# A change to a kernel

A Trainium2 kernel in raw Bass. Each change is traced through the code before it is run; then its result is given, and at the end why.

## The inputs

From the reference program:

~~~python
D_MODEL = 1024
BATCH = 1
SEQ = 1024
DEPTH = 1
MEM_LEN = 256
MLA_HEADS = 8
QK_NOPE_DIM = 64
QK_ROPE_DIM = 32
V_HEAD_DIM = 64
Q_LORA_RANK = 384
KV_LORA_RANK = 256
MLA_OUT = MLA_HEADS * V_HEAD_DIM
CONV_GROUPS = 8
CONV_DIM = 512
CONV_WIDTH = 3
GROUP_DIM = 64
MIX_WIDTH = MLA_OUT + CONV_DIM
IN_PROJ_COLS = Q_LORA_RANK + KV_LORA_RANK + QK_ROPE_DIM + 3 * CONV_DIM
ROPE_THETA = 10000.0
Q_BLOCK = 128
X_HEADS = 4
X_HEAD_DIM = D_MODEL // X_HEADS
PEER_HEADS = 8
PEER_KEYS = 128
PEER_EXPERTS = PEER_KEYS * PEER_KEYS
PEER_QDIM = 128
PEER_TOPK = 16
PEER_BLOCK = 128
EPS = 1e-6
kernel_name = 'hybrid_mla_shortconv_memxattn_peer'
_drawn_inputs = setup_inputs
def setup_inputs(seed: int = 0) -> dict:
    key = jax.random.key(seed)
    ks = iter(jax.random.split(key, 32))
    f32 = jnp.float32
    def nrm(shape, scale):
        return jax.random.normal(next(ks), shape, f32) * scale
    def gain(shape):
        return 1.0 + 0.02 * jax.random.normal(next(ks), shape, f32)
    L = DEPTH
    x = jax.random.normal(next(ks), (BATCH, SEQ, D_MODEL), f32)
    mem = jax.random.normal(next(ks), (BATCH, MEM_LEN, D_MODEL), f32)
    offs = jax.random.randint(next(ks), (BATCH, 1), 0, 1024, dtype=jnp.int32)
    positions = offs + jnp.arange(SEQ, dtype=jnp.int32)[None, :]
    return {
        'x': x,
        'mem': mem,
        'positions': positions,
        'g_mix': gain((L, D_MODEL)),
        'w_in': nrm((L, D_MODEL, IN_PROJ_COLS), D_MODEL ** -0.5),
        'g_q': gain((L, Q_LORA_RANK)),
        'w_uq': nrm((L, Q_LORA_RANK, MLA_HEADS * (QK_NOPE_DIM + QK_ROPE_DIM)), Q_LORA_RANK ** -0.5),
        'g_kv': gain((L, KV_LORA_RANK)),
        'w_ukv': nrm((L, KV_LORA_RANK, MLA_HEADS * (QK_NOPE_DIM + V_HEAD_DIM)), KV_LORA_RANK ** -0.5),
        'conv_w': nrm((L, CONV_WIDTH, CONV_DIM), CONV_WIDTH ** -0.5),
        'g_out': gain((L, MIX_WIDTH)),
        'w_o': nrm((L, MIX_WIDTH, D_MODEL), MIX_WIDTH ** -0.5),
        'g_x': gain((L, D_MODEL)),
        'g_mem': gain((L, D_MODEL)),
        'w_xq': nrm((L, D_MODEL, D_MODEL), D_MODEL ** -0.5),
        'w_xkv': nrm((L, D_MODEL, 2 * D_MODEL), D_MODEL ** -0.5),
        'w_xo': nrm((L, D_MODEL, D_MODEL), D_MODEL ** -0.5),
        'g_ffn': gain((L, D_MODEL)),
        'w_pq': nrm((L, D_MODEL, PEER_HEADS * PEER_QDIM), D_MODEL ** -0.5),
        'sub_keys': nrm((L, PEER_HEADS, 2, PEER_KEYS, PEER_QDIM // 2), (PEER_QDIM // 2) ** -0.5),
        'u_experts': nrm((L, PEER_EXPERTS, D_MODEL), D_MODEL ** -0.5),
        'v_experts': nrm((L, PEER_EXPERTS, D_MODEL), PEER_HEADS ** -0.5),
        'g_final': gain((D_MODEL,)),
    }
def setup_inputs(seed=0):
    import zlib
    import numpy as np
    out = dict(_drawn_inputs(seed))
    spreads = {}
    factors = {'g_q': 3.173, 'g_out': 2.716, 'g_x': 8.0, 'g_mem': 8.0, 'g_ffn': 22.886, 'g_final': 7.96}
    for name, (base, spread) in spreads.items():
        noise = np.random.default_rng([zlib.crc32(name.encode()), seed]).standard_normal(out[name].shape)
        drawn = base * np.exp(spread * noise) if base else spread * noise
        out[name] = __import__('jax').numpy.asarray(drawn.astype(out[name].dtype))
    for name, factor in factors.items():
        out[name] = (out[name] * factor).astype(out[name].dtype)
    return out
~~~

## The kernel

This version passes the check below. Parts that the changes do not touch are left out, as marked.

~~~python
import math
from contextlib import ExitStack
import concourse.bass as bass
from concourse import mybir
F32 = mybir.dt.float32
BF16 = mybir.dt.bfloat16
U32 = mybir.dt.uint32
I32 = mybir.dt.int32
ALU = mybir.AluOpType
ACT = mybir.ActivationFunctionType
AX_X = mybir.AxisListType.X
P = 128
SEQ = 1024
D = 1024
KT = D // P
BLOCKS = SEQ // P
MEM = 256
HEADS = 8
# ... lines 19 to 22 left out
QT, KVT = QRANK // P, KVRANK // P
# ... lines 24 to 27 left out
XHEADS, XDIM = 4, 256
# ... lines 29 to 37 left out
HALFC = 512
HB = 2
NG = BLOCKS // HB
GT = HB * P
HH = HB * HEADS
WRING = 4
HSLOTS = 3
WCHUNK = 2048
# ... lines 46 to 57 left out
PARTS_BEFORE = [sum(first < b for first, *_ in PARTS) for b in range(BLOCKS + 1)]
ROOM = {"x": 3, "xT": 1, "c": 3, "kr": 1, "gc": 3, "hx": 3, "gb": 3, "q": 1, "kv": 1, "qT": 1, "head": 1, "oT": 1,
        "wo": 3, "hT": 2, "xq": 2, "xs": 1, "pT": 2, "ox": 1, "cb": 2, "nT": 2, "pq": 3, "ps": 1}
FEWER = {"x": 3, "gc": 1, "hx": 1, "gb": 1, "wo": 1, "kr": 1, "hT": 1, "pT": 1, "oT": 1, "ps": 1}
FIRST_UNITS = 13
ROOMS = [dict((stage, 0) for stage in ROOM)] + [dict((stage, n - (FEWER.get(stage, 0) if g == 1 else 0)) for stage, n in ROOM.items()) for g in range(1, NG)]
STAGES = [("x", 1), ("xT", 2 * HB), ("c", 3), ("kr", 1), ("gc", 2), ("hx", 2), ("gb", 2), ("q", 2 * HB), ("kv", 2 * HB),
          ("qT", 2 * HB), ("head", HH + 4), ("oT", HB), ("wo", 2 * HB), ("hT", 1), ("xq", 2 * HB), ("xs", 2 * HB), ("pT", 1),
          ("ox", 2 * HB), ("cb", 2 * HB),
          ("nT", 1), ("pq", 4), ("ps", 2 * HB)]
HALVED = ("head", "wo", "pT", "cb", "nT", "pq", "ps")
# ... lines 69 to 86 left out
assert all(units_before_keys(g) > (2 * g - 2) * BLOCK_PAIRS + (KEEP_AT if g > 1 else 2 * KEEP_AT) for g in range(1, NG))
ROWS = SEQ * EXPERTS // P
OWNED = [n % ROWS_A_TURN < OWN and not (n // 2 in HALVED_PAIRS and n % 2) for n in range(ROWS)]
OWN_BEFORE = [sum(OWNED[:n]) for n in range(ROWS + 1)]
# ... lines 91 to 93 left out
G_MIX, G_Q, G_KV, G_OUT, G_X, G_MEM = 0, KT, KT + QT, KT + QT + KVT, 2 * KT + QT + KVT, 3 * KT + QT + KVT
G_COLS = 4 * KT + QT + KVT
# ... lines 96 to 107 left out
            + [(w["keys"], 0, PHEADS * PKEYS)]
            + [(w["w_pq"], c, WCHUNK) for c in range(2, 4)])
C_CQ, C_CKVR, C_CONV, C_UQ, C_UKV, C_HEAD, C_O, C_XQ, C_XK, C_XV, C_XO, C_PQ, C_KEYS = 0, 2, 4, 10, 12, 13, 16, 20, 24, 25, 26, 30, 32
CHUNKS = 35
# ... lines 112 to 125 stand in the diff
        jobs += [("m", "kv", 2 * part + i, "AD"[i]) for i in range(2)]
        if part == 0:
            jobs += [(0, "xT", i, "D") for i in range(2 * HB)]
    for g in range(NG):
# ... lines 130 to 150 left out
        if g == 0:
            for stage, at, who in (("wo", (0, 2), "D"), ("hT", (0, 1), "D"), ("xqb", (0, 1), "A"), ("xs", (0, 2), "A"), ("pT", (0, 1), "A"),
                                   ("oxb", (0, 1), "A"), ("cb", (0, 2), "D"), ("hT", (2, 3), "D"), ("nT", (0, 1), "A"),
# ... lines 154 to 158 left out
        add("wo", 2 * HB, "D")
        add("hT", 2 * HB, "D")
# ... lines 161 to 176 left out
def chunk_last_jobs():
    last = []
    for g in range(NG):
# ... lines 180 to 183 left out
        if g == 0:
            last += last[-4:-1]
            last += [("late", LATE_WO)] * 2 + [("late", LATE_WO + 1)] * 2
# ... lines 187 to 219 left out
def layer_kernel(nc, w, out):
    ctx = ExitStack()
    with ctx:
# ... lines 223 to 226 left out
        def sem(name):
            return ctx.enter_context(nc.semaphore(name))
# ... lines 229 to 239 left out
        ident = own("ident", [P, P])
        bones = own("bones", [P, P])
        mask = own("mask", [P, P])
        gcol = own("gcol", [P, G_COLS])
# ... lines 244 to 305 left out
        T = own("T", [P, KT, GT])
        ot = at("ot", t0, [P, HB, HALFC])
        vals_n = at("vals_n", t0 + 4, [P, HEADS, HB, VDIM])
        t0 = where[0]
        T2 = own("T2", [P, KT, GT])
        gcb = at("gcb", t0, [P, 4, GT])
        gsq = at("gsq", t0, [P, 4, GT])
        osq = at("osq", t0, [P, HB, HALFC])
# ... lines 314 to 336 left out
        xqs = at("xqs", r0, [P, 4, WCHUNK])
        values_0 = at("values_0", r0 + 32, [P, 3, WCHUNK])
        xkT = at("xkT", r0 + 56, [P, KT, MEM])
# ... lines 340 to 345 left out
        ps = ctx.enter_context(nc.psum_tensor("ps", [P, 8, HALFC], F32))
        acc = ps[:, 6:8, :].rearrange("p a c -> p (a c)")
        qk = (qk0, qk1)
        consts_in = sem("consts_in")
# ... lines 350 to 354 left out
        stream_set = sem("stream_set")
        w_in = [sem(f"w_in{i}") for i in range(WRING)]
        xk_in = [sem(f"xk_in{i}") for i in range(KEY_CHUNKS)]
# ... lines 358 to 363 stand in the diff
        pool_set = sem("pool_set")
        dve_set = sem("dve_set")
        angle_set = sem("angle_set")
        sincos_set = sem("sincos_set")
        bank_set = sem("bank_set")
        act_out = sem("act_out")
        dve_out = sem("dve_out")
# ... lines 371 to 418 left out
        def emptied(eng, part, stage, i):
            n = JOB[part, stage, i]
            eng.wait_ge(act_out if EMPTIER[n] == "A" else dve_out, COUNT[n])
# ... lines 422 to 430 left out
        def head_vals(g, hd):
            return wbuf[:, chunk_no(g, C_HEAD + 2) % WRING, hd % HRING * HALFC:(hd % HRING + 1) * HALFC]
        def chunk_in(eng, no):
            eng.wait_ge(w_in[no % WRING], CHUNK_IN[no])
        def first_xo(c, k):
            if c == 2:
                return (xo_2a, xo_2b)[k // 2][:, k % 2 * HALFC:(k % 2 + 1) * HALFC]
# ... lines 438 to 446 stand in the diff
            return values_0[:, hd - 1, :] if hd else xqT_0[:]
        def tokens(b):
            return slice(b * P, (b + 1) * P)
        def half_cols(half):
            return slice(half * HALFC, (half + 1) * HALFC)
# ... lines 452 to 456 left out
        def take(gen, n=1):
            for _ in range(n):
                if gen is not None:
                    next(gen, None)
# ... lines 461 to 464 left out
        def _(sp):
            def released(no):
# ... lines 467 to 469 left out
                elif last[0] == "late":
                    sp.wait_ge(late_set, last[1] + 1)
                elif last[0] == "score":
# ... lines 473 to 475 left out
            def load_chunk(no, src, cols):
                if no >= WRING:
                    released(no)
                sp.dma_start(wbuf[:, no % WRING, 0:cols], src).then_inc(w_in[no % WRING], 16)
            def load_head(g, hd):
# ... lines 481 to 483 left out
                else:
                    sp.wait_ge(score_set, g * HH + HB * (hd - HRING + 1))
# ... lines 486 to 488 left out
                else:
                    sp.wait_ge(weigh_set, g * HH + HB * (hd - HRING + 1))
                sp.dma_start(head_vals(g, hd)[:, 0:n * VDIM], vals_d[hd, :, 0:n, :].rearrange("p b d -> p (b d)"))\
                    .then_inc(val_in[hd % HRING], 16)
            def loads(g, first, last):
                for c, (src, k, cols) in list(enumerate(block_chunks(w)))[first:last]:
                    load_chunk(chunk_no(g, c), src[k], cols)
            def output_weights(c, hh):
                half, q = c // 2, c % 2
# ... lines 498 to 503 stand in the diff
                    for j in (3, 1, 2, 0):
                        if j == 0:
# ... lines 506 to 512 stand in the diff
                else:
                    loads(g, 0, C_HEAD)
                if g:
# ... lines 516 to 521 left out
                if g + 1 < NG:
                    emptied(sp, g, "kv", 2 * HB - 1)
                    sp.dma_start(vals_d[:, :, g * HB:(g + 1) * HB, :].rearrange("h p b d -> p h b d"), vals_n[:]).then_inc(vals_stored, 16)
                    emptied(sp, g, "kT", 2 * HB - 1)
                    sp.dma_start(keys_d[0:HEADS * QK, g * GT:(g + 1) * GT].rearrange("(h k) t -> k h t", k=QK), kT_n[:]).then_inc(keys_stored, 16)
                if g:
                    for hd in range(HRING, HEADS):
# ... lines 529 to 537 stand in the diff
                filled(sp, g, "oT", HB - 1)
                if g == 0:
                    sp.wait_ge(keys_stored, 16)
                    for c, first, second in ((0, xo_0[:, 0:D], xo_0[:, D:]), (1, xo_1[:, 0:D], xo_1[:, D:]),
# ... lines 542 to 549 stand in the diff
                        for hh in range(2):
                            sp.dma_start(w["cross_b"][c][:, hh * D:(hh + 1) * D].rearrange("p (t c) -> p t c", t=2),
                                         output_weights(c, hh)).then_inc(xo_stored, 16)
                sp.dma_start(g_ffn[:], w["g_ffn"].to_broadcast([P, D])).then_inc(gffn_in, 16)
# ... lines 554 to 568 left out
            for name, dst in (("gcol", gcol[:]), ("pos", posi[:])):
                sp.dma_start(dst, w[name]).then_inc(consts_in, 16)
            sp.dma_start(invf[:], w["inv_freq"].to_broadcast([P, HALF])).then_inc(consts_in, 16)
            sp.dma_start(memx[:], w["mem"].rearrange("(m p) d -> p m d", p=P)).then_inc(mem_in, 16)
            load_x(0, h, x_in)
            for n in range(KEY_CHUNKS):
                sp.dma_start(xqs[:, n, :], w["w_xkv"][n]).then_inc(xk_in[n], 16)
                if n == 1:
                    for k in range(TAPS):
                        sp.dma_start(convw[:, k, :], w["conv_w"][0, k * CONV:(k + 1) * CONV].rearrange("(m p) -> p m", p=P),
                                     allow_slow_non_contiguous=True).then_inc(taps_in, 16)
# ... lines 580 to 586 left out
        def _(pool):
# ... lines 588 to 592 left out
            made(pool.memset(ident[:], 0.0))
            made(pool.affine_select(out=ident[:], in_=ident[:], compare_op=ALU.not_equal, fill=1.0, base=0,
# ... lines 595 to 610 left out
            assert done[0] == POOL_CONSTS, done[0]
# ... lines 612 to 631 left out
        def _(act):
            def root(dst, src, width, times=1.0, bias=0):
                return act.activation(dst, src, ACT.Sqrt, bias=eps[:, bias:bias + 1], scale=times / width)
            def keep_h(b):
# ... lines 636 to 638 left out
                act.copy(acc_v[:, b % 2, :], h[:, b % HB, :]).then_inc(h_set, 1)
# ... lines 640 to 642 left out
            def row_work():
                for p in range(PAIRS + 5):
# ... lines 645 to 660 left out
                    elif at_pair == 4 and b:
                        act.wait_ge(out_set, b)
                        act.dma_start(out[(b - 1) * P:b * P, :], acc_v[:, (b - 1) % 2, :]).then_inc(out_stored[(b - 1) % 2], 16)
                    if p < PAIRS:
                        for r in range(2):
# ... lines 666 to 673 left out
                            if OWNED[n]:
# ... lines 675 to 678 left out
                                act.activation(diag[:, m % DIAGS, :], ident[:], ACT.Copy,
# ... lines 680 to 682 left out
                    yield
            def memory_keys():
                for part in range(KEY_PARTS):
                    filled(act, "m", "kv", 2 * part)
                    act.copy(xkT[:, 4 * part:4 * part + 2, :], bank("m", "kv", 2 * part).rearrange("p (k m) -> p k m", k=2))\
                        .then_inc(act_out, 1)
            def late_out(f):
# ... lines 690 to 697 stand in the diff
                act.wait_ge(x_in, 16 * (g + 1))
                for b in range(HB):
                    act.drain()
# ... lines 701 to 704 left out
            def front(g, work):
# ... lines 706 to 711 left out
                for i, (first, n) in enumerate(LATENTS):
# ... lines 713 to 716 left out
                    for m in range(n):
                        ins = act.activation(lat[:, first + m, :], two[:, m, :], ACT.Copy,
                                             scale=gcol[:, G_Q + first + m:G_Q + first + m + 1])
# ... lines 720 to 722 left out
                act.copy(krs[:].rearrange("p b r -> p (b r)"), bank(g, "kr", 0)[:, 0:HB * ROPE]).then_inc(act_out, 1)
                for i in range(2):
                    take(work, ROOMS[g]["gc"])
                    filled(act, g, "gc", i)
                    act.copy(gcb[:, 2 * i:2 * i + 2, :].rearrange("p m t -> p (m t)"), bank(g, "gc", i)).then_inc(act_out, 1)
# ... lines 728 to 732 left out
                for i in range(2):
                    take(work, ROOMS[g]["gb"])
                    emptied(act, g, "gb", i)
                    act.activation(gsq[:, 2 * i:2 * i + 2, :], T2[:, 4 + 2 * i:6 + 2 * i, :], ACT.Square).then_inc(gsq_set, 1)
                act.wait_ge(latr_set, g + 1)
                for b in range(HB + 1):
# ... lines 739 to 756 left out
                    if b == 1 and g:
                        act.drain()
                        act.copy(h[:], xs[:]).then_inc(stream_set, 1)
                        act.drain()
                    if b:
                        take(work, ROOMS[g]["qT"])
                        for s in range(2):
                            i = 2 * (b - 1) + s
                            filled(act, g, "qT", i)
                            act.copy(qT[:, 4 * s:4 * s + 4, tokens(b - 1)],
                                     bank(g, "qT", i)[0:QK, :].rearrange("p (h t) -> p h t", h=4)).then_inc(act_out, 1)
                        for s in range(2):
                            i = 2 * (b - 1) + s
                            filled(act, g, "kT", i)
                            act.copy(kT_n[:, 4 * s:4 * s + 4, tokens(b - 1)],
                                     bank(g, "kT", i)[0:QK, :].rearrange("p (h t) -> p h t", h=4)).then_inc(act_out, 1)
                        take(work, ROOMS[g]["qT"])
                def exps(i):
                    n = key_blocks(g, i) * P
                    act.wait_ge(max_set, g * HH + i + 1)
                    act.activation(probs[:, i % 3, 0:n], head_scores(i, n), ACT.Exp, bias=nmx[:, i % 4:i % 4 + 1],
                                   accum_out=rsum[:, i % HB, i // HB:i // HB + 1]).then_inc(prob_set, 1)
                def turned(i, part):
                    n, first = key_blocks(g, i) * P, part * HALFC
                    if first >= n:
                        return
                    j, m = g * HH + i, min(n - first, HALFC)
# ... lines 784 to 786 left out
                    act.copy(probT[:, i % 2, first:first + m], ps[:, 4, 0:m]).then_inc(pt_set, 1)
                def heads_out(half):
                    act.wait_ge(weigh_set, g * HH + 8 * half + 8)
                    act.wait_ge(yc_set, (g + 1) * 4)
                    src = ps[:, 5, :].rearrange("p (q b d) -> p b q d", q=4, b=HB)
                    cols = slice(4 * VDIM * half, 4 * VDIM * (half + 1))
                    act.copy(ot[:, :, cols].rearrange("p b (q d) -> p b q d", q=4), src)
                    act.activation(osq[:, :, cols].rearrange("p b (q d) -> p b q d", q=4), src, ACT.Square).then_inc(o_out, 1)
                for i in range(HH + 5):
                    if i < HH + 4:
# ... lines 797 to 799 left out
                    if 3 <= i < HH + 3:
                        turned(i - 3, 0)
                    if 1 <= i < HH + 1:
                        exps(i - 1)
                    if 3 <= i < HH + 3:
                        turned(i - 3, 1)
                    if g == 0 and i < HH + 4:
# ... lines 807 to 819 stand in the diff
                        act.wait_ge(late_dve, LATE_WO // 2 + 2)
                    else:
                        emptied(act, g, stage, HB + b)
                    act.drain()
                    act.activation(junk[:], h[:, b, :], ACT.Square, accum_out=ss[:, col + b:col + b + 1])
                def turned_out(stage, i, tile):
                    filled(act, g, stage, i)
                    act.copy(tile[:, 4 * (i % 2):4 * (i % 2) + 4, tokens(i // 2)],
                             bank(g, stage, i).rearrange("p (k t) -> p k t", k=4)).then_inc(act_out, 1)
                def cross_exps(i, before):
                    half, b = i // HB, i % HB
                    act.wait_ge(xmax_set, g * 2 * HB + before + 1)
                    for hh in range(2):
                        hd = 2 * half + hh
                        ins = act.activation(xprobs[:, b, hd * MEM:(hd + 1) * MEM],
                                             bank(g, "xs", i)[:, hh * MEM:(hh + 1) * MEM], ACT.Exp,
# ... lines 836 to 838 left out
                def features_out(stage, i):
                    filled(act, g, stage, i)
                    act.copy(T2[:, 2 * i:2 * i + 2, :].rearrange("p m t -> p (m t)"), bank(g, stage, i)).then_inc(act_out, 1)
                def block_out(stage, b, j):
                    filled(act, g, stage, 2 * b + j)
                    act.copy(T2[:, 4 * j:4 * j + 4, tokens(b)], bank(g, stage, 2 * b + j).rearrange("p (m t) -> p m t", m=4))\
                        .then_inc(act_out, 1)
                def scores_out(b, j):
                    for c in range(2):
# ... lines 848 to 850 left out
                        act.copy(choice[:, b, first:first + HALFC], bank(g, "ps", i)).then_inc(act_out, 1)
# ... lines 852 to 855 left out
                def block_queries_out(b):
                    filled(act, g, "pqb", b)
                    act.copy(T2[:, 0:4, tokens(b)], bank(g, "pqb", b).rearrange("p (m t) -> p m t", m=4)).then_inc(act_out, 1)
                if g == 0:
                    block_squares("wo", 0, 4, 12, XDIM, 2)
# ... lines 861 to 868 left out
                    block_squares("wo", 1, 4, 12, XDIM, 2)
# ... lines 870 to 874 left out
                    late_out(LATE_XQ)
# ... lines 876 to 904 left out
                root(std[:, 12:12 + HB], ss[:, 4:4 + HB], D, XDIM, 2).then_inc(root_set, 1)
# ... lines 906 to 955 left out
        def _(pe):
# ... lines 957 to 961 left out
            def turn(part, stage, i, src, tiles=4, rows=P):
                dst = open_bank(part, stage, i)
                for k in range(tiles):
                    tr = pe.transpose(dst[0:rows, k * P:(k + 1) * P], src(k), ident[:])
                tr.then_inc(bank_set, 1)
            def row_work():
                for n in range(-2, 2 * PAIRS):
                    if n >= 0 and OWNED[n]:
# ... lines 970 to 972 left out
                        if n == 0:
                            pe.wait_ge(late_act, LATE_WO // 2 + 1)
                            pe.wait_ge(late_dve, LATE_WO // 2 + 2)
# ... lines 976 to 988 left out
            def project(g, stage, i, c, src, b, step):
                dst = open_bank(g, stage, i)
                for q in range(2):
# ... lines 992 to 995 left out
                    for k in range(4):
                        mm = pe.matmul(dst, src[:, 4 * q + k, tokens(b)],
                                       first_xo(c + q - C_XO, k) if early(g, c) else chunk(chunk_no(g, c + q))[:, k * HALFC:(k + 1) * HALFC],
# ... lines 999 to 1014 left out
            def turn_x(g, i):
                pe.wait_ge(scaled_set, 2 + g * HB + i // 2 + 1)
                turn(g, "xT", i, lambda k: (xn if g else xs)[:, i // 2, (4 * (i % 2) + k) * P:(4 * (i % 2) + k + 1) * P])
            def memory_keys():
                for part in range(KEY_PARTS):
# ... lines 1020 to 1024 left out
                    for i in range(2):
                        dst = open_bank("m", "kv", 2 * part + i)
                        for ct in (2 * i, 2 * i + 1):
                            for k in range(KT):
                                first = k % 4 * HALFC + ct * P
                                mm = pe.matmul(dst[:, ct % 2 * MEM:(ct % 2 + 1) * MEM], xqs[:, 2 * part + k // 4, first:first + P],
                                               memT[:, k, :], start=(k == 0), stop=(k == KT - 1))
                        mm.then_inc(bank_set, 1)
            def late_work():
                for f in range(LATE_XW):
# ... lines 1035 to 1038 left out
                    if f >= 2:
                        pe.wait_ge(late_dve if f % 2 else late_act, 1)
                    for k in range(KT):
                        mm = pe.matmul(late_bank(f), memT[:, k, m * P:(m + 1) * P],
                                       values_chunk(2 * half + k // 4)[:, k % 4 * HALFC:(k % 4 + 1) * HALFC],
                                       start=(k == 0), stop=(k == KT - 1))
                        if k == KT - 1:
# ... lines 1046 to 1062 stand in the diff
                for half in range(2):
                    for q in range(2):
                        c = C_O + 2 * half + q
                        chunk_in(pe, chunk_no(0, c))
                        for k in range(4):
                            mm = pe.matmul(late_bank(LATE_WO + half), T2[:, 4 * q + k, tokens(1)],
                                           chunk(chunk_no(0, c))[:, k * HALFC:(k + 1) * HALFC],
                                           start=(q == 0 and k == 0), stop=(q == 1 and k == 3))
                            if q == 1 and k == 3:
                                mm.then_inc(late_set, 1)
                            yield
                emptied(pe, 0, "hT", 3)
                pe.wait_ge(late_dve, LATE_WO // 2 + 1)
                for m in range(4):
                    for q in range(2):
                        for k in range(4):
                            mm = pe.matmul(late_bank(LATE_XQ)[:, m * P:(m + 1) * P], xqs[:, q, k * HALFC + m * P:k * HALFC + (m + 1) * P],
                                           T[:, 4 * q + k, tokens(1)], start=(q == 0 and k == 0), stop=(q == 1 and k == 3))
                            if m == 3 and q == 1 and k == 3:
                                mm.then_inc(late_set, 1)
                        yield
            def front(g, work):
# ... lines 1085 to 1089 left out
                emptied(pe, g, "xT", 2 * HB - 1)
# ... lines 1091 to 1094 left out
                for b in range(HB):
                    for k in range(KT):
                        first = k % 4 * (KVRANK + ROPE) + KVRANK
                        mm = pe.matmul(dst[:, b * ROPE:(b + 1) * ROPE], T[:, k, tokens(b)],
                                       chunk(chunk_no(g, C_CKVR + k // 4))[:, first:first + ROPE],
                                       start=(k == 0), stop=(k == KT - 1))
                mm.then_inc(bank_set, 1)
                units(work, ROOMS[g]["kr"])
                for i in range(2):
                    features(g, "gc", i, [(C_CONV, (2 * i + m) * P, HALFC) for m in range(2)], spaced(work, ROOMS[g]["gc"], 16))
# ... lines 1105 to 1112 left out
                for stage, c in (("hx", C_CONV + 2), ("gb", C_CONV + 4)):
                    for i in range(2):
                        features(g, stage, i, [(c, (2 * i + m) * P, HALFC) for m in range(2)], spaced(work, ROOMS[g][stage], 16))
                emptied(pe, g, "c", 2)
                for b in range(HB + 1):
# ... lines 1118 to 1141 left out
                    if b:
                        pe.wait_ge(qk_set, g * HB + b)
                        tile = qk[(b - 1) % 2]
                        for s in range(2):
                            turn(g, "qT", 2 * (b - 1) + s, lambda k: tile[:, 4 * s + k, :], rows=QK)
                        units(work, ROOMS[g]["qT"])
                        for s in range(2):
                            turn(g, "kT", 2 * (b - 1) + s, lambda k: tile[:, HEADS + 4 * s + k, :], rows=QK)
                        units(work, ROOMS[g]["qT"])
                emptied(pe, g, "kT", 2 * HB - 1)
                def score(i):
# ... lines 1153 to 1157 left out
                    if i >= 2:
                        pe.wait_ge(prob_set, g * HH + i - 1)
                    old = g * GT
                    for c in range(0, old, HALFC):
                        m = min(HALFC, old - c)
# ... lines 1163 to 1166 left out
                    pe.matmul(dst[:, n - P:n], ident[:], mask[:], start=False, stop=True, skip_group_check=True)\
                        .then_inc(score_set, 1)
                def turn_probs(i, part):
                    j = g * HH + i
# ... lines 1171 to 1176 left out
                    for k in blocks:
                        tr = pe.transpose(ps[:, 4, k % 4 * P:(k % 4 + 1) * P], probs[:, i % 3, k * P:(k + 1) * P], ident[:])
                    tr.then_inc(turn_set, 1)
                def weigh(i):
# ... lines 1181 to 1184 left out
                    pe.wait_ge(pt_set, TURNS[g * HH + i + 1])
# ... lines 1186 to 1192 left out
                for i in range(HH + 4):
                    if i < HH:
                        score(i)
                    if 3 <= i < HH + 3:
                        turn_probs(i - 3, 0)
                    units(work, ROOMS[g]["head"])
                    if g == 0:
                        take(late, LATE_AT_TURN[i])
                    if i >= 4:
# ... lines 1202 to 1215 stand in the diff
                    emptied(pe, g, "oT", b)
                    project(g, "wo", i, C_O + 2 * half, T2, b, spaced(work, ROOMS[g]["wo"], 8))
                def turn_stream(i):
                    if g == 0 and i >= 2:
                        pe.wait_ge(late_dve, LATE_WO // 2 + 1 + i % 2)
                    elif g == 0:
# ... lines 1222 to 1235 stand in the diff
                            for k in range(4):
                                mm = pe.matmul(dst[:, m * P:(m + 1) * P], xqs[:, 2 * j + q, k * HALFC + m * P:k * HALFC + (m + 1) * P],
                                               T[:, 4 * q + k, tokens(b)], start=(q == 0 and k == 0), stop=(q == 1 and k == 3))
                    mm.then_inc(bank_set, 1)
                def cross_scores(i):
                    half, b = i // HB, i % HB
                    if g:
                        chunk_in(pe, chunk_no(g, C_XK))
                        emptied(pe, g, "xq", 2 * half + 1)
                        keys = chunk(chunk_no(g, C_XK)).rearrange("p (k m) -> p k m", k=KT)
                    else:
                        emptied(pe, "m", "kv", 2)
                        emptied(pe, "m", "kv", 3)
                        if i == 1:
                            pe.wait_ge(late_act, LATE_WO // 2 + 1)
                        else:
                            emptied(pe, g, "xqb", 2 * b + half)
                        keys = xkT
                    dst = open_bank(g, "xs", i)
                    for hh in range(2):
                        for dt in range(2):
                            n = 2 * (2 * half + hh) + dt
                            mm = pe.matmul(dst[:, hh * MEM:(hh + 1) * MEM], T2[:, n, tokens(b)], keys[:, n, :],
                                           start=(dt == 0), stop=(dt == 1))
                    mm.then_inc(bank_set, 1)
                def turn_cross(i):
                    pe.wait_ge(xprob_set, g * HB + i // 2 + 1)
                    turn(g, "pT", i, lambda k: xprobs[:, i // 2, (4 * (i % 2) + k) * P:(4 * (i % 2) + k + 1) * P])
                def cross_values(i):
                    chunk_in(pe, chunk_no(g, C_XV))
                    values = chunk(chunk_no(g, C_XV))
                    emptied(pe, g, "pT", 2 * HB - 1)
# ... lines 1268 to 1274 left out
                def block_cross_values(b, j):
                    emptied(pe, g, "pT", 2 * b + 1)
# ... lines 1277 to 1282 left out
                def cross_out(i, n_units):
                    half, b = i // HB, i % HB
                    if g:
                        emptied(pe, g, "ox", 2 * HB - 1)
                    else:
                        emptied(pe, g, "oxb", 2 * b + 1)
                    project(g, "cb", i, C_XO + 2 * half, T2, b, spaced(work, n_units, 8))
                def turn_normed(i):
                    bb = g * HB + i // 2
                    pe.wait_ge(hn_set, bb + 1)
                    turn(g, "nT", i, lambda k: hn[:, bb % 3, (4 * (i % 2) + k) * P:(4 * (i % 2) + k + 1) * P])
                def queries(i, n_units):
                    features(g, "pq", i, [(C_PQ + 3 * (i // 2), (2 * i + m) % 4 * P, HALFC) for m in range(2)],
# ... lines 1296 to 1407 left out
            late = late_work()
# ... lines 1409 to 1414 left out
        def _(dve):
# ... lines 1416 to 1547 left out
            def choices():
                for part in range(len(PARTS)):
                    yield from topk(part)
                    yield "part"
# ... lines 1552 to 1556 left out
            def row_work():
                for p in range(PAIRS + 5):
# ... lines 1559 to 1561 left out
                    elif at_pair < 28 and at_pair % 2:
# ... lines 1563 to 1567 left out
                    if p + 2 in PART_AT:
                        assert parts_done[0] > PART_AT[p + 2]
# ... lines 1570 to 1580 left out
                    yield
            def gains(first, tiles):
                return gcol[:, first:first + tiles].unsqueeze(2).to_broadcast([P, tiles, P])
# ... lines 1584 to 1599 left out
                    filled(dve, "m", "kv", 2 * part + 1)
                    dve.tensor_copy(xkT[:, 4 * part + 2:4 * part + 4, :], bank("m", "kv", 2 * part + 1).rearrange("p (k m) -> p k m", k=2))\
                        .then_inc(dve_out, 1)
            def late_out(f):
# ... lines 1604 to 1614 stand in the diff
                if g and stage == "wo" and i == 0:
                    dve.wait_ge(stream_set, g)
                dve.tensor_tensor(h[:, b, half_cols(half)], h[:, b, half_cols(half)], bank(g, stage, i), ALU.add)\
                    .then_inc(dve_out, 1)
            def front(g, work):
# ... lines 1620 to 1631 left out
                emptied(dve, g, "ss", 0)
                dve.reciprocal(rinv[:, 4:4 + 2 * HB], std[:, 4:4 + 2 * HB]).then_inc(latr_set, 1)
                dve.tensor_copy(z[:, :, 0:2], zt[:])
                for i in range(2):
                    take(work, ROOMS[g]["hx"])
                    filled(dve, g, "hx", i)
                    emptied(dve, g, "gc", i)
# ... lines 1639 to 1658 left out
                def turned_pairs(b):
                    tile = qk[b % 2]
                    emptied(dve, g, "kr", 0)
                    dve.tensor_copy(tile[:, HEADS:, NOPE:], krs[:, b, :].unsqueeze(1).to_broadcast([P, HEADS, ROPE]))
                    emptied(dve, g, "kv", 2 * b + 1)
# ... lines 1664 to 1675 left out
                def group_roots(b):
                    emptied(dve, g, "gss", b)
# ... lines 1678 to 1680 left out
                    for m in range(2 * b, 2 * b + 2):
                        dve.scalar_tensor_tensor(out=T2[:, 4 + m, :], in0=T2[:, 4 + m, :],
                                                 scalar=gcol[:, G_OUT + 4 + m:G_OUT + 5 + m], in1=gsq[:, m, :],
# ... lines 1684 to 1693 left out
                def biggest(i):
                    n = key_blocks(g, i) * P
                    dve.wait_ge(score_set, g * HH + i + 1)
                    dve.tensor_reduce(nmx[:, i % 4:i % 4 + 1], head_scores(i, n), AX_X, ALU.max, negate=True).then_inc(max_set, 1)
                for i in range(HH + 4):
                    take(work, ROOMS[g]["head"])
                    if i < HH:
                        biggest(i)
                    if g == 0:
# ... lines 1703 to 1708 stand in the diff
                dve.tensor_tensor(ostd[:], rsum[:], rsum[:], ALU.mult)
# ... lines 1710 to 1717 stand in the diff
                dve.reciprocal(orin[:], orin[:])
                dve.drain()
                for b in range(HB):
                    o3 = ot[:, b, :].rearrange("p (h d) -> p h d", h=HEADS)
# ... lines 1722 to 1735 stand in the diff
                    if i == 0 and g + 1 < NG:
                        dve.wait_ge(vals_stored, 16 * (g + 1))
                    dve.tensor_tensor(T[:, 4 * q:4 * q + 4, tokens(b)], bank(g, "hT", i).rearrange("p (k t) -> p k t", k=4),
                                      gains(G_X + 4 * q, 4), ALU.mult).then_inc(dve_out, 1)
                def spread(b):
                    emptied(dve, g, "xs", HB + b)
                    dve.reciprocal(xrin[:, b, :], xsum[:, b, :])
                    dve.drain()
                    x4 = xprobs[:, b, :].rearrange("p (h m) -> p h m", h=XHEADS)
                    dve.tensor_tensor(x4, x4, xrin[:, b, :].unsqueeze(2).to_broadcast([P, XHEADS, MEM]), ALU.mult)\
# ... lines 1746 to 1762 left out
                if g == 0:
                    for i in (0, 2):
                        add_to_h(g, "wo", i)
# ... lines 1766 to 1771 left out
                    for f in (LATE_WO, LATE_WO + 1):
                        late_out(f)
# ... lines 1774 to 1832 left out
            dve.memset(eps[:, 2:3], XDIM * EPS).then_inc(dve_set, 1)
            dve.wait_ge(consts_in, 16 * 3)
# ... lines 1835 to 1910 left out
~~~

## The check

Each version is built for the chip and then run in the instruction-level simulator with its race detector on. The run must end, and the outputs must be finite and agree with the reference within bounds. A version can fail by a data race, a semaphore race, a deadlock, NaN or inf, wrong values, a read of memory that it has not written, or a refusal by the build. The simulator fills memory that was never written with NaN and refuses most reads of bytes that still belong to an earlier tile.

## Change 1, to the kernel above

~~~diff
--- before.py
+++ after.py
@@ -112,14 +112,16 @@
 HRING = 4
 KEY_PARTS = 2
 KEY_CHUNKS = 2 * KEY_PARTS
-LATE_XW, LATE_WO, LATE_XQ = 4, 20, 22
-LATE_STEPS = [4] * LATE_XW + [1] * (LATE_WO - LATE_XW)
-LATE_ENDS = [sum(LATE_STEPS[:f + 1]) for f in range(LATE_WO)]
-LATE_AT_TURN = [1, 1, 1, 1, 2, 1, 2, 1, 2, 1, 2, 1] + [2, 2, 2, 1, 1, 1, 1, 0]
+LATE_XW = LATE_WO = 4
+LATE_XQ = 6
+LATE_STEPS = [4] * LATE_XW
+LATE_ENDS = [sum(LATE_STEPS[:f + 1]) for f in range(LATE_XW)]
+LATE_AT_TURN = [1] * 16 + [0] * 4
+XQ_AT_TURN = {8: (0, 0), 10: (0, 1), 12: (1, 0), 14: (1, 1), 16: (2, 0), 18: (2, 1)}
 def late_at(turn):
     before = sum(LATE_AT_TURN[:turn])
     return [f for f, end in enumerate(LATE_ENDS) if before < end <= before + LATE_AT_TURN[turn]]
-assert len(LATE_AT_TURN) == HH + 4 and LATE_ENDS[LATE_WO - 7] == sum(LATE_AT_TURN)
+assert len(LATE_AT_TURN) == HH + 4 and LATE_ENDS[-1] == sum(LATE_AT_TURN)
 def bank_jobs():
     jobs = [("m", "mT", i, "D") for i in range(4)]
     for part in range(KEY_PARTS):
@@ -358,6 +360,8 @@
         xv_in = [sem(f"xv_in{i}") for i in range(4)]
         xqT_in = [sem(f"xqT_in{i}") for i in range(4)]
         xo_in = [sem(f"xo_in{i}") for i in range(4)]
+        gx_in = sem("gx_in")
+        xq_turned = sem("xq_turned")
         late_set = sem("late_set")
         late_act = sem("late_act")
         late_dve = sem("late_dve")
@@ -438,9 +442,6 @@
             return (xo_0, xo_1, None, xo_3)[c][:, k * HALFC:(k + 1) * HALFC]
         def late_bank(f):
             return ps[:, 6 + f % 2, :]
-        def late_xw(f):
-            half, kt = divmod(f - LATE_XW, KT)
-            return xqs[:, 2 * half + kt // 4, kt % 4 * HALFC:(kt % 4 + 1) * HALFC]
         def values_chunk(j):
             return values_3[:] if j == 3 else values_0[:, j, :]
         def turned_queries(hd):
@@ -498,6 +499,12 @@
                 return w["w_xo"][2 * q + hh].rearrange("p (t s c) -> p s t c", t=2, s=2)[:, half]
             def load_x(g, dst, there):
                 sp.dma_start(dst[:], w["x"][g * GT:(g + 1) * GT, :].rearrange("(b p) d -> p b d", p=P)).then_inc(there, 16)
+            def load_queries(hd):
+                src = w["w_xqT"][hd].rearrange("(j a) (s i c) -> i s a j c", j=4, s=2, i=4)
+                for i in range(4):
+                    for s in range(2):
+                        sp.dma_start(turned_queries(hd)[32 * i:32 * i + 32, s * D:(s + 1) * D].rearrange("a (j c) -> a j c", j=4),
+                                     src[i, s]).then_inc(xqT_in[hd], 16)
             def front(g):
                 if g == 0:
                     loads(g, 0, C_CONV)
@@ -506,7 +513,12 @@
                             sp.wait_ge(sincos_set, 1)
                         sp.dma_start(values_chunk(j), w["w_xkv"][KEY_CHUNKS + j]).then_inc(xv_in[j], 16)
                     loads(g, C_CONV, C_HEAD)
-                    sp.dma_start(turned_queries(0), w["w_xqT"][0]).then_inc(xqT_in[0], 16)
+                    load_queries(0)
+                    sp.wait_ge(consts_in, 16 * 3)
+                    for n in range(KT):
+                        sp.dma_start(gcol[n * 16:(n + 1) * 16, G_X:G_X + KT],
+                                     w["gcol"][:, G_X + n:G_X + n + 1].rearrange("(a k) m -> a (k m)", k=KT),
+                                     allow_slow_non_contiguous=True).then_inc(gx_in, 16)
                     emptied(sp, "m", "kv", 2)
                     emptied(sp, "m", "kv", 3)
                     sp.dma_start(w["xk"][0], xkT[:].rearrange("p k m -> p (k m)")).then_inc(xk_stored, 16)
@@ -529,9 +541,9 @@
                         load_head(g, hd)
                 loads(g, C_O, C_XQ)
                 if g == 0:
-                    for hd, f in ((1, 1), (2, 3), (3, 3)):
+                    for hd, f in ((1, 1), (2, 1), (3, 3)):
                         sp.wait_ge(late_set, f + 1)
-                        sp.dma_start(turned_queries(hd), w["w_xqT"][hd]).then_inc(xqT_in[hd], 16)
+                        load_queries(hd)
                     sp.wait_ge(late_act, LATE_XW // 2)
                     sp.wait_ge(late_dve, LATE_XW // 2)
                     sp.dma_start(w["xv"][0], xv[:].rearrange("p m d -> p (m d)")).then_inc(xv_stored, 16)
@@ -542,8 +554,7 @@
                                              (2, xo_2a[:], xo_2b[:]), (3, xo_3[:, 0:D], xo_3[:, D:])):
                         for hh, dst in enumerate((first, second)):
                             sp.dma_start(dst.rearrange("p (t c) -> p t c", t=2), output_weights(c, hh)).then_inc(xo_in[c], 16)
-                    sp.wait_ge(late_act, LATE_WO // 2)
-                    sp.wait_ge(late_dve, LATE_WO // 2)
+                    sp.wait_ge(xq_turned, 2 * XHEADS)
                     for c in range(4):
                         sp.dma_start(w["cross_a"][c], xqs[:, c, :]).then_inc(xq_stored, 16)
                     for c in range(4):
@@ -690,8 +701,6 @@
                 act.wait_ge(late_set, f + 1)
                 if f < LATE_XW:
                     act.copy(xv[:, f % 2, half_cols(f // 2)], late_bank(f)).then_inc(late_act, 1)
-                elif f < LATE_WO:
-                    act.copy(late_xw(f), late_bank(f)).then_inc(late_act, 1)
                 else:
                     act.copy(T2[:, 0:4, tokens(1)], late_bank(f).rearrange("p (m t) -> p m t", m=4)).then_inc(late_act, 1)
             def enter(g, work=None, units=0):
@@ -807,13 +816,8 @@
                         for f in late_at(i):
                             if f % 2 == 0:
                                 late_out(f)
-                if g == 0:
-                    late_out(LATE_WO - 6)
                 act.wait_ge(oss_set, g + 1)
                 act.activation(orin[:], ostd[:], ACT.Sqrt, scale=1.0 / VDIM).then_inc(root_set, 1)
-                if g == 0:
-                    late_out(LATE_WO - 4)
-                    late_out(LATE_WO - 2)
                 take(work, HB * ROOMS[g]["oT"])
                 def squares(stage, b, col):
                     if (g, stage, b) == (0, "wo", 1):
@@ -1046,17 +1050,6 @@
                             mm.then_inc(late_set, 1)
                         if k % 2:
                             yield
-                for f in range(LATE_XW, LATE_WO):
-                    half, kt = divmod(f - LATE_XW, KT)
-                    if kt == 0:
-                        for hh in range(2):
-                            pe.wait_ge(xqT_in[2 * half + hh], 16)
-                    pe.wait_ge(late_dve if f % 2 else late_act, f // 2)
-                    for n in range(4):
-                        tr = pe.transpose(late_bank(f)[:, n * P:(n + 1) * P],
-                                          turned_queries(2 * half + n // 2)[:, n % 2 * D + kt * P:n % 2 * D + (kt + 1) * P], ident[:])
-                    tr.then_inc(late_set, 1)
-                    yield
                 pe.wait_ge(late_act, LATE_WO // 2)
                 pe.wait_ge(late_dve, LATE_WO // 2)
                 emptied(pe, 0, "oT", 1)
@@ -1202,14 +1195,10 @@
                         weigh(i - 4)
                     if 3 <= i < HH + 3:
                         turn_probs(i - 3, 1)
-                if g == 0:
-                    take(late, 4)
                 units(work, HB * ROOMS[g]["oT"])
                 for b in range(HB):
                     pe.wait_ge(ot_set, g * HB + b + 1)
                     turn(g, "oT", b, lambda k: ot[:, b, k * P:(k + 1) * P])
-                if g == 0:
-                    take(late, 2)
                 pe.wait_ge(yc_set, (g + 1) * 4)
                 for i in (0, 2) if g == 0 else range(2 * HB):
                     half, b = i // HB, i % HB
@@ -1222,14 +1211,13 @@
                         emptied(pe, g, "wo", HB * i)
                     else:
                         emptied(pe, g, "wo", HB + i // 2)
-                    turn(g, "hT", i, lambda k: h[:, i // 2, (4 * (i % 2) + k) * P:(4 * (i % 2) + k + 1) * P])
+                    turn(g, "hT", i, lambda k: h[:, i // 2, :].rearrange("p (c k) -> p k c", k=KT)[:, 4 * (i % 2) + k])
                 def cross_queries(i):
                     features(g, "xq", i, [(C_XQ + 2 * (i // 2), (2 * i + m) % 4 * P, HALFC) for m in range(2)],
                              spaced(work, ROOMS[g]["xq"], 16))
                 def block_cross_queries(b, j):
                     emptied(pe, g, "hT", 2 * b + 1)
-                    pe.wait_ge(late_act, LATE_WO // 2)
-                    pe.wait_ge(late_dve, LATE_WO // 2)
+                    pe.wait_ge(xq_turned, 2 * XHEADS)
                     dst = open_bank(g, "xqb", 2 * b + j)
                     for m in range(4):
                         for q in range(2):
@@ -1604,11 +1592,14 @@
                 dve.wait_ge(late_set, f + 1)
                 if f < LATE_XW:
                     dve.tensor_copy(xv[:, f % 2, half_cols(f // 2)], late_bank(f)).then_inc(late_dve, 1)
-                elif f < LATE_WO:
-                    dve.tensor_copy(late_xw(f), late_bank(f)).then_inc(late_dve, 1)
                 else:
                     dve.tensor_tensor(h[:, 1, half_cols(f - LATE_WO)], h[:, 1, half_cols(f - LATE_WO)], late_bank(f), ALU.add)\
                         .then_inc(late_dve, 1)
+            def turn_queries(hd, q):
+                dve.wait_ge(xqT_in[hd], 16 * 8)
+                dve.transpose(xqs[:, 2 * (hd // 2) + q, :].rearrange("p (k n) -> p k n", k=4)[:, :, hd % 2 * XDIM:(hd % 2 + 1) * XDIM]
+                              .rearrange("p k (s a) -> p k s a", a=32),
+                              turned_queries(hd).rearrange("p (s c k) -> p k s c", k=KT, c=32)[:, 4 * q:4 * q + 4]).then_inc(xq_turned, 1)
             def add_to_h(g, stage, i):
                 half, b = i // HB, i % HB
                 filled(dve, g, stage, i)
@@ -1703,6 +1694,8 @@
                         for f in late_at(i):
                             if f % 2:
                                 late_out(f)
+                        if i in XQ_AT_TURN:
+                            turn_queries(*XQ_AT_TURN[i])
                 dve.wait_ge(o_out, 2 * g + 2)
                 for b in range(HB):
                     dve.tensor_reduce(oss[:, b, :], osq[:, b, :].rearrange("p (h d) -> p h d", h=HEADS), AX_X, ALU.add)
@@ -1710,8 +1703,6 @@
                 dve.drain()
                 dve.scalar_tensor_tensor(out=ostd[:], in0=ostd[:], scalar=VDIM * EPS, in1=oss[:], op0=ALU.mult, op1=ALU.add)\
                     .then_inc(oss_set, 1)
-                if g == 0:
-                    late_out(LATE_WO - 5)
                 first = min(1, HB * ROOMS[g]["oT"])
                 take(work, first)
                 dve.wait_ge(root_set, roots(g, 2))
@@ -1722,14 +1713,15 @@
                     dve.tensor_tensor(o3, o3, orin[:, b, :].unsqueeze(2).to_broadcast([P, HEADS, VDIM]), ALU.mult)\
                         .then_inc(ot_set, 1)
                 if g == 0:
-                    late_out(LATE_WO - 3)
+                    turn_queries(3, 0)
                 take(work, HB * ROOMS[g]["oT"] - first)
                 for b in range(HB):
                     filled(dve, g, "oT", b)
                     dve.tensor_tensor(T2[:, 0:4, tokens(b)], bank(g, "oT", b).rearrange("p (k t) -> p k t", k=4),
                                       gains(G_OUT, 4), ALU.mult).then_inc(dve_out, 1)
                 if g == 0:
-                    late_out(LATE_WO - 1)
+                    turn_queries(3, 1)
+                    dve.wait_ge(gx_in, 16 * KT)
                 def turned_h(i):
                     b, q = i // 2, i % 2
                     filled(dve, g, "hT", i)
~~~

### Trace

1. Hunks in order.
- Constants: `LATE_XW = LATE_WO = 4`, `LATE_XQ = 6`, new step tables, and `XQ_AT_TURN`.
- Semaphores `gx_in` and `xq_turned` are new.
- `late_xw` is gone.
- `load_queries` splits each head load into 8 DMAs.
- `front` of SP loads head 0 that way and rewrites gcol columns G_X..G_X+7.
- Head 2 now loads after `late_set` 2.
- The store of xqs waits on `xq_turned`.
- ACT loses its xqs copies. PE loses 16 transposes and six takes.
- `turn_stream` reads h at stride 8.
- `block_cross_queries` waits on `xq_turned`.
- DVE gains `turn_queries` (six calls in turns, two later) and a wait on `gx_in`.

2. Late counts. LATE_ENDS = 4, 8, 12, 16, and the sixteen ones sum to 16, so the assert holds. `late_work` yields at odd k, four times per f. PE therefore ends f=0 in turn 3, f=1 in turn 7, f=2 in turn 11 and f=3 in turn 15. `late_at` gives the same turns to ACT (0, 2) and DVE (1, 3). For f=2 PE waits `late_act` 1, given after turn 3. For f=3 it waits `late_dve` 1, given after turn 7. No cycle there.

3. After the turns `late_act` = 2 and `late_dve` = 2, equal to `LATE_WO // 2`, which PE awaits before the wo matmuls. DVE then makes 3 and 4 with f=4, 5, and ACT makes 3 with f=6. The waits `LATE_WO // 2 + 1`, `+ 2` and `+ 1 + i % 2` ask for 3, 4 and 3 or 4. `late_set` runs 1..7, and `("late", LATE_WO)` waits 5. Banks are 6, 7, 6 as before. The old generator had consumed 16+16 yields after oT. The new one has consumed 16 with 16 yields removed, so it is paused at the same point.

4. Are the value chunks free when the heads overwrite them? f=0, 1 read chunks 0, 1 and f=2, 3 read chunks 2, 3. Head 1 goes to `values_0[:, 0]` and head 2 to `values_0[:, 1]`, both after `late_set` 2, when f=0 and f=1 are complete. Head 3 goes to `values_0[:, 2]` after `late_set` 4. MATMULs complete in order, so each is covered.

5. Contents of the load. By the removed transposes, w_xqT[hd][p, s·1024+d] is W[d, 256hd+128s+p]. The new source `(j a) (s i c) -> i s a j c` puts row 32j+a, column 1024s+256i+c into partition 32i+a, column 1024s+256j+c. Hence partition 32i+a, column 256S+c' holds W[256i+c', 256hd+32S+a], with S=4s+j. First: i=0, s=0. Last: i=3, s=1 fills partitions 96..127, columns 1024..2047. All 128×2048 are written. Each side has 32×4×256 elements, and the SBUF side steps partitions only in dim 0. Eight DMAs give 128, which is `16 * 8`, the full total.

6. Contents of the DVE transpose. The input view has c' = 8c+k, so block (partition 32i+a, column c) holds W[256i+8c+k, 256hd+32S+a]. A 32×32 block transpose puts it at partition 32i+c, position a. Partition p then holds W[8p+k, 256hd+32S+a]. The output slice for hd=3, q=1 is xqs chunk 3, k 0..3, columns 256..511 of each 512, meaning rows 8p+4..8p+7. Shapes are [128, 4, 8, 32] on both sides. Steps are 1, 256, 8 in and 512, 32, 1 out, where the last two dims also merge. Only 32×32 blocks are possible on DVE, as the Trainium skill's VectorE page says, and no block crosses a quadrant. It lists SBUF as the destination, which xqs is. Whether the builder takes a view of more than two dims here is not printed, and the skill does not say. xqs spans 32 KiB for 4×2048, so elements are 4 bytes. The skill names no dtype bar.

7. Does the moving side agree? `h ... "p (c k) -> p k c"` at index 4(i%2)+k gives elements 8c+k', so T[c, k', token] = h[token, 8c+k']. This matches xqs row 8p+k. The read is [128, 128] with step 8 inside one partition. The same `turn_stream` serves g≥1, whose xq chunks should be the stored `cross_a`, a copy of the permuted xqs. `block_chunks` is left out, so its C_XQ source cannot be confirmed.

8. Gains. For n, source elements g_x[128n+8a+k] go to gcol[16n+a, G_X+k] = g_x[8(16n+a)+k], the needed order. At n=7 the partitions are 112..127. Could it race with the first gcol load? SP waits `consts_in` 48, all three loads. Printed readers of gcol use G_Q and G_OUT columns, other bytes, and G_X is read only in `turned_h`, after `gx_in` 128 = 8·16. The grouping `(k m)` has m=1, so it reduces to one step.

9. Is xqs free at turn 8, against about turn 12 before? PE reads key chunks from it in `memory_keys`. DVE itself waited `filled(dve, "m", "kv", 3)`, incremented after PE's last such matmul, so that reader is closed. Which other tensors share r0 is partly in left-out lines.

10. Deadlock over xqT_in? Head 0 is issued before the heads. Turn 12 wants head 1, which SP issues after `loads(g, C_O, C_XQ)` and `late_set` 2 (PE turn 7). The old PE wanted head 1 in its turn 12 as well, f=4 ending at step 17. Turn 16 wants head 2, under the same condition. The call (3, 0) wants `late_set` 4, PE turn 15, which needs only DVE turns up to 15. SP's later waits come behind the issue. No cycle.

11. `xq_turned`: six in turns 8..18, plus (3,0) and (3,1), makes 8 = `2 * XHEADS`. The store of xqs and `block_cross_queries` both await 8. Late xq reads xqs after hT 3 is emptied, which DVE does after (3,1) on its own FIFO with that increment, so it is ordered.

12. Could xo loads hit a head still being read? They follow oT filled, hence `ot_set`, hence DVE turn 18, so heads 0..2 are done. Head 3 is still pending. The old PE transposes f=18, 19 also read heads 2 and 3 after oT, while SP's loads needed no PE work later than oT filled; the xo tensors therefore could not share head 3's bytes in a version that passed the race detector. ACT's `squares` awaits DVE's wo work, after both calls.

13. Among the removed waits, PE's `xqT_in` waits moved to DVE, and ACT's eight and DVE's eight late copies went with their transposes. Banks 6 and 7 stay guarded by the counts of step 3.

14. Weighing: layouts, counts and orders agree wherever lines are printed. The riskiest access is DVE's early write of xqs, closed by the wait on the last key bank. What remains is the builder's view of the multi-dimensional transpose and the unseen aliases at r0. The forecast is a pass.

Verdict before the run: it passes the check (chance of passing: 83 in 100).

### Result

The version failed with a data race.

~~~text
RaceCondition: Single-core race (core 0)
WRITE(h_116) without proper synchronization with prior op READ(h_116) which is PE instruction #451, but this WRITE is only synchronized with PE instructions through #448.
Prior Instruction I-12777 :  PE Matmult wait:S[act_out]>=26 out=[dt.float32@ps_set+1536:[[4096, 128], [1, 128]]] in=[dt.float32@ident_49_set:[[128, 128], [1, 128]], dt.float32@h_116_set:[[2048, 128], [8, 128]]] start_tensor_calc=True stop_tensor_calc=True is_transpose=True tile_size=(128, 128) tile_position=(0, 0) 
Current Instruction I-18854 : DVE TensorTensor wait:S[bank_set]>=45 out=[dt.float32@h_116_set+512:[[2048, 128], [1, 512]]] in=[dt.float32@h_116_set+512:[[2048, 128], [1, 512]], dt.float32@ps_set+1024:[[4096, 128], [1, 512]]] op=AluOpType.add  update:S[dve_out]++1
  Fi
~~~

## Trying a fix

The message names PE's `hT` transpose, waiting on `act_out` 26, as the reader: `h` offset 0, step 8, count 128, so columns 0 to 1016 of block 0. The writer, waiting on `bank_set` 45, adds bank 2 into columns 512 to 1023: `add_to_h(0, "wo", 2)`. The message's end is cut. In `turn_stream`, i=0 waits only for `emptied(pe, g, "wo", HB * i)`, that is wo 0, the lower half. That sufficed while i=0 read columns 0 to 511. The change's `rearrange("p (c k) -> p k c", k=KT)` makes each `hT` tile span both halves, but the waits stayed. For i=2, `LATE_WO // 2 + 1 + i % 2` asks for 3, only f=4's half of block 1: the same slip. Both turns of a block must await its second addition: wo `HB`, or `late_dve` 4. For g≥1, `HB + i // 2` already names it. Mending the waits keeps the strided read that the permuted weights need.

~~~diff
--- before.py
+++ after.py
@@ -1207,7 +1207,7 @@
                 def turn_stream(i):
                     if g == 0 and i >= 2:
-                        pe.wait_ge(late_dve, LATE_WO // 2 + 1 + i % 2)
+                        pe.wait_ge(late_dve, LATE_WO // 2 + 2)
                     elif g == 0:
-                        emptied(pe, g, "wo", HB * i)
+                        emptied(pe, g, "wo", HB)
                     else:
                         emptied(pe, g, "wo", HB + i // 2)
~~~

Each block's transposes now follow both DVE additions. PE projects wo 0 and 2 before the first turn, and `bank_jobs` lists both before hT 0. For block 1, DVE runs `late_out` 4 and 5 together; a deadlock would need PE to issue f=5 only between turns 2 and 3, in left-out lines, which is unlikely. No count changes. Wrong values could still appear if later groups' query chunks or the transpose view differ from the trace's reading. Chance of passing: 85 in 100.

The patched version passed the check.

The run confirms that the four waits for g=0 give the order that was missing, and no second fault showed; the patched version was not run on a chip. The patch cures the fault and keeps the whole change. The first transpose can no longer overlap the second addition, whose result its strided read needs. The block 1 edit was not tested alone, and the forecast's deadlock estimate rested on left-out lines.

## Why change 1 failed

A read must be ordered after the write of every byte whose new value it needs. Before the change, turns i=0 and i=2 read only half 0 of their block, so waiting for that half's addition was enough. The strided view removed that protection.

The transpose needs the sum, so its wait has to name the later addition. A chip would be harmed: the Trainium skill's architecture page calls engines independent unless a semaphore intervenes, so half 1 may be transposed before its addition.

The trace in hindsight. The fault lies in steps 3 and 7. Step 7 examined "The read is [128, 128] with step 8 inside one partition" and checked only the layout against xqs. It had the columns 8c+k', with c from 0 to 127, but never asked who writes columns 512..1023 or which wait covers them. Step 3 listed "3, 4 and 3 or 4" as the late counts and accepted them because DVE and ACT reach those counts, without pairing each with the bytes read.

The printed code sufficed. `half, b = i // HB, i % HB` makes wo job 2 half 1 of block 0, and `h[:, 1, half_cols(f - LATE_WO)]` makes late count 3 half 0 only. Step 14's claim that orders "agree wherever lines are printed" was therefore false, and so was its naming of the early write of xqs as the riskiest access. Step 1 also miscounts, with no bearing on the fault: the removed PE loop fills 16 banks with four transposes each, 64 in all. The yield counts of step 2, the load shapes of step 5 and the `xq_turned` total of step 11 recount correctly.

To carry over. When a change turns a contiguous slice into a strided view of a tensor that is written in parts, recompute which columns each read spans, and check that the read is ordered after the writer of every part it spans, by its own wait or by an order that already holds, for each branch and index.
